# A change to a kernel

A Trainium2 kernel in raw Bass. Each change is traced through the code before it is run; then its result is given, and at the end why.

## The inputs

From the reference program:

~~~python
D_MODEL = 1024
BATCH = 1
SEQ = 512
DEPTH = 2
N_MIXERS = 2
HEAD_DIM = 64
N_Q_HEADS = D_MODEL // HEAD_DIM
N_KV_HEADS = N_Q_HEADS // 4
GROUP = N_Q_HEADS // N_KV_HEADS
ROT_DIM = HEAD_DIM // 4
ROPE_THETA = 500000.0
WINDOW = 128
BLOCK = 128
IDX_HEADS = 8
IDX_DIM = 64
IDX_ROT_DIM = IDX_DIM // 4
TOPK_MAX = 256
D_FF = 4 * D_MODEL
EPS = 1e-6
N_A = (DEPTH + 1) // 2
N_B = DEPTH // 2
QD = N_Q_HEADS * HEAD_DIM
KVD = N_KV_HEADS * HEAD_DIM
A_IN = QD + 2 * KVD
B_SPLITS = [QD, QD + KVD, QD + 2 * KVD, QD + 2 * KVD + IDX_HEADS * IDX_DIM,
            QD + 2 * KVD + IDX_HEADS * IDX_DIM + IDX_DIM]
B_IN = B_SPLITS[-1] + IDX_HEADS
kernel_name = "hybrid_swa_sink_dsa_trunk"
_drawn_inputs = setup_inputs
def setup_inputs(seed: int = 0) -> dict:
    key = jax.random.key(seed)
    ks = jax.random.split(key, 10)
    f32 = jnp.float32
    x = jax.random.normal(ks[0], (BATCH, SEQ, D_MODEL), f32)
    positions = jnp.broadcast_to(jnp.arange(SEQ, dtype=jnp.int32)[None, :], (BATCH, SEQ))
    norm_gains = 1.0 + 0.05 * jax.random.normal(ks[1], (DEPTH, 4, D_MODEL), f32)
    w_mlp_up = jax.random.normal(ks[2], (DEPTH, D_MODEL, D_FF), f32) * D_MODEL ** -0.5
    w_mlp_down = jax.random.normal(ks[3], (DEPTH, D_FF, D_MODEL), f32) * D_FF ** -0.5
    a_w_in = jax.random.normal(ks[4], (N_A, D_MODEL, A_IN), f32) * D_MODEL ** -0.5
    a_w_out = jax.random.normal(ks[5], (N_A, QD, D_MODEL), f32) * QD ** -0.5
    a_sinks = 0.5 * jax.random.normal(ks[6], (N_A, N_Q_HEADS), f32)
    b_w_in = jax.random.normal(ks[7], (N_B, D_MODEL, B_IN), f32) * D_MODEL ** -0.5
    b_w_out = jax.random.normal(ks[8], (N_B, QD, D_MODEL), f32) * QD ** -0.5
    return {"x": x, "positions": positions, "norm_gains": norm_gains,
            "w_mlp_up": w_mlp_up, "w_mlp_down": w_mlp_down,
            "a_w_in": a_w_in, "a_w_out": a_w_out, "a_sinks": a_sinks,
            "b_w_in": b_w_in, "b_w_out": b_w_out}
def setup_inputs(seed=0):
    import zlib
    import numpy as np
    out = dict(_drawn_inputs(seed))
    spreads = {}
    factors = {'a_sinks': 2.935}
    for name, (base, spread) in spreads.items():
        noise = np.random.default_rng([zlib.crc32(name.encode()), seed]).standard_normal(out[name].shape)
        drawn = base * np.exp(spread * noise) if base else spread * noise
        out[name] = __import__('jax').numpy.asarray(drawn.astype(out[name].dtype))
    for name, factor in factors.items():
        out[name] = (out[name] * factor).astype(out[name].dtype)
    return out
~~~

## The kernel

This version passes the check below. Parts that the changes do not touch are left out, as marked.

~~~python
import concourse.bass as bass
from concourse import mybir
from contextlib import ExitStack
P = 128
D, SEQ, DEPTH = 1024, 512, 2
NH, NKV, HD = 16, 4, 64
GROUP = NH // NKV
FF = 4 * D
IDX_HEADS, IDX_DIM = 8, 64
TOPK = min(256, SEQ // 4)
EPS = 1e-6
KT = D // P
NB = SEQ // P
QD, KVD = NH * HD, NKV * HD
# ... lines 15 to 19 left out
UNIT = 4 * 512
# ... lines 21 to 24 left out
KI_COLS = IDX_DIM + IDX_HEADS
# ... lines 26 to 33 left out
U = {"in0": 0, "out0": 6, "mlp0": 10, "qi": 51, "ki": 53, "in1": 54, "out1": 60, "mlp1": 64}
FIRSTS = {"in0": 0, "out0": 3, "mlp0": 5, "qi": 15, "ki": 16, "in1": 16, "out1": 19, "mlp1": 21}
PRODUCTS = (("A11", "B11"), ("S1", "T1"), ("S2", "T2"), ("S4", "B22"), ("A12", "B21"), ("S3", "T3"), ("A22", "T4"))
A_PLACE = (0, 1, 2, 3, 0, 1, 2)
# ... lines 38 to 59 left out
def raw_loads():
    order = [(u, u % 2) for u in range(2, U["mlp0"])]
    for layer in range(DEPTH):
# ... lines 63 to 113 left out
def d_no(layer, what, a, j):
# ... lines 115 to 117 left out
        return 22
    if what == "qi":
        return 19 + j + (j >= 3)
# ... lines 121 to 129 stand in the diff
        order += [("k", 7), ("q", 11), ("q", 12), ("q", 13), ("q", 14)]
    for n in range(-1, 17):
        pts = [("pt", K) for K in pt_of(layer, n - 1)] if 0 <= n - 1 < TURNS else []
        order += pts[:2]
        order += [("q", q_no(layer, c, j)) for c, j in Q_TURN[layer].get(n, ())]
        order += [("h", 2 * layer + 1, j, h) for j in H_TURN[layer].get(n, ()) for h in range(2)]
        order += pts[2:]
    turned = [j for js in H_TURN[layer].values() for j in js]
    order += [("h", 2 * layer + 1, j, h) for j in range(NB) if j not in turned for h in range(2)]
    return order
T_ORDER = (t_order(0), t_order(1))
# ... lines 141 to 146 stand in the diff
def o_bank(layer, pair):
    return (6 - 4 * layer) + pair % 2
def idx_bank(X):
    return (s_bank(1, 0), s_bank(1, 1), o_bank(1, 0), o_bank(1, 1))[X % 4]
# ... lines 151 to 153 left out
    return (2 * ((PARTS * q + i) % 2) + j + 4 * layer) % 8
def down_bank(layer, c, j):
# ... lines 156 to 162 stand in the diff
    with ctx:
        offset = [1280]
        def at(name, shape, dt, off):
            return nc.alloc_sbuf_tensor_at(name, [P] + shape, dt, offset=off)
# ... lines 167 to 174 left out
        def sem(name):
            return ctx.enter_context(nc.semaphore(name))
        X = sb("X", [NB, D])
        regions_at = offset[0]
        regions = [(sb(f"r{n}_hi", [KT, SEQ], f32r), sb(f"r{n}_lo", [KT, SEQ], f32r)) for n in range(2)]
        hid = [[tuple(at(f"hid{n}_{m}_{part}", [4, HALF], f32r, regions_at + 32768 * n + 8192 * m + 4096 * h)
                      for h, part in enumerate(("hi", "lo"))) for m in range(4)] for n in range(2)]
        hid_last = [[tuple(at(f"hid_last{n}_{g}_{part}", [4, SEQ], f32r, regions_at + 32768 * n + 8192 * m)
                           for part, m in (("hi", g), ("lo", 3 - g))) for g in range(2)] for n in range(2)]
        w_raw = sb("w_raw", [2, UNIT])
# ... lines 185 to 190 stand in the diff
        early = [(at(f"early{n}_hi", [UNIT], f32r, big + 16384 * n), at(f"early{n}_lo", [UNIT], f32r, big + 16384 * n + 8192))
                 for n in range(2)]
        kvs_at = offset[0]
        kvs = sb("kvs", [NB, 512])
        ki_hi, ki_lo = sb("ki_hi", [SEQ], f32r), sb("ki_lo", [SEQ], f32r)
        score = sb("score", [NB - 1, SEQ])
# ... lines 197 to 203 left out
        yb_at = offset[0]
# ... lines 205 to 212 left out
        ident = sb("ident", [P + 8])
        inv_freq = ident[:, P:P + HALF_ROT]
        band = sb("band", [2 * P])
        cos_t, sin_t = sb("cos_t", [NB, ROT]), sb("sin_t", [NB, ROT])
        gT = sb("gT", [DEPTH * 4 * KT])
        rope_t, rope_u = at("rope_t", [8, ROT], f32, offset[0]), at("rope_u", [8, ROT], f32, offset[0] + 512)
        offset[0] += 1024
# ... lines 220 to 226 stand in the diff
        own = band[:, P:2 * P]
        half_neg, eps4 = small[:, 0:4], small[:, 4:8]
# ... lines 229 to 231 left out
        sq = small[:, 36:44].rearrange("p (j c) -> p j c", j=NB)
        sq_sum, rs_y = small[:, 44:48], small[:, 52:56]
# ... lines 234 to 246 stand in the diff
        d_done, kv_out, q_out, y_out = sem("d_done"), sem("kv_out"), sem("q_out"), sem("y_out")
        rope_v, k_roped, q_roped = sem("rope_v"), sem("k_roped"), sem("q_roped")
        k_t, k_hi_done, k_lo_done = sem("k_t"), sem("k_hi_done"), sem("k_lo_done")
        q_t, q_hi_done, q_lo_done = sem("q_t"), sem("q_hi_done"), sem("q_lo_done")
        ki_out, ki_tok_t, ki_tok_out, ki_roped, ki_twice_done = (sem("ki_out"), sem("ki_tok_t"), sem("ki_tok_out"),
                                                                 sem("ki_roped"), sem("ki_twice_done"))
        ki_t, ki_hi_done, ki_lo_done, wi_done = sem("ki_t"), sem("ki_hi_done"), sem("ki_lo_done"), sem("wi_done")
        idx_ready, idx_relu, idx_acc, top_v = sem("idx_ready"), sem("idx_relu"), sem("idx_acc"), sem("top_v")
        s_ready, s_masked, sink_put, exp_done = sem("s_ready"), sem("s_masked"), sem("sink_put"), sem("exp_done")
        inv_done, p_done = sem("inv_done"), sem("p_done")
        pt_ready, pt_out, pv_done = sem("pt_ready"), sem("pt_out"), sem("pv_done")
        o_hi_done, o_lo_done = sem("o_hi_done"), sem("o_lo_done")
        sq_done, yg_done, yg_last_done, ms_done, rs_y_done, x_new = (sem("sq_done"), sem("yg_done"), sem("yg_last_done"), sem("ms_done"),
                                                                 sem("rs_y_done"), sem("x_new"))
        msx_v = sem("msx_v")
        tile_done, tile_out = sem("tile_done"), sem("tile_out")
        up_hi_done, up_lo_done, up_used = sem("up_hi_done"), sem("up_lo_done"), sem("up_used")
        part_done, part_out = sem("part_done"), sem("part_out")
        relu_done, half_used, hid_hi_done, hid_lo_done = sem("relu_done"), sem("half_used"), sem("hid_hi_done"), sem("hid_lo_done")
        s_made, t_made, s3_made, t3_made, acc_v = sem("s_made"), sem("t_made"), sem("s3_made"), sem("t3_made"), sem("acc_v")
        a_hi_done, a_lo_done, b_hi_done, b_lo_done = sem("a_hi_done"), sem("a_lo_done"), sem("b_hi_done"), sem("b_lo_done")
        out_in = sem("out_in")
# ... lines 269 to 272 left out
        def in_reg(layer):
            return regions[layer]
# ... lines 275 to 417 left out
        def h_no(norm, j, h):
            return 8 * norm + 2 * j + h
        @block.sync
        def _(sp):
            def fetch(key, src):
                place, _ = RAW[key]
                dst = raw(place).rearrange("p (k n) -> p k n", k=4)
                for a in range(2):
                    sp.dma_start(dst[64 * a:64 * a + 64], src(a)).then_inc(w_in[place], 16)
            def load(u, src):
                sp.wait_ge(*low_of(u - 2))
# ... lines 429 to 436 left out
            def load_out(layer):
                w = b_out if layer else a_out
                for c in range(2):
                    for p in range(2):
                        def src(a):
                            r0 = 512 * p + 256 * a
                            return w[r0:r0 + 256, 512 * c:512 * c + 512].rearrange("(r c) n -> c r n", c=HD)
                        load(U[f"out{layer}"] + 2 * c + p, src)
            def load_gain(norm):
                layer, n = NORMS[norm]
                r0 = (layer * 4 + n) * KT
                if norm > 1:
                    sp.wait_ge(x_new, 8 * (norm - 1))
                v = gains[r0:r0 + KT, :].rearrange("(o k) p -> o (k p)", o=1)
                sp.dma_start(G[:], v.broadcast_to([P, D])).then_inc(post_gain_in, 16)
            def load_mlp(layer):
# ... lines 453 to 463 left out
                sp.wait_ge(x_new, 8 * (2 * layer + 1))
                fetch_down(0, "B22")
                sp.wait_ge(*low_of(up_unit(layer, 0, 2)))
                fetch_down(0, "B12")
                sp.wait_ge(*low_of(up_unit(layer, 0, 3)))
                fetch_down(0, "B11")
                sp.wait_ge(xs_done, 8 * layer + 8)
                fetch_up(1, 0)
                load_gain(2 + 2 * layer)
                for q in range(LAST):
                    n = q + 1
                    sp.wait_ge(*low_of(up_unit(layer, n, 0)))
                    fetch_up(n, 1)
                    sp.wait_ge(*t_of(layer, q, "T1", 1))
                    sp.wait_ge(*t_of(layer, q, "T3", 1))
                    fetch_down(q, "B21")
                    for m in (2, 3):
                        sp.wait_ge(*low_of(up_unit(layer, n, m - 1)))
                        fetch_up(n, m)
                    sp.wait_ge(b_lo_done, part_no(layer, q, 3, 1))
                    sp.wait_ge(*t_of(layer, q, "T3", 1))
                    if n < LAST:
                        fetch_down(n, "B22")
                        sp.wait_ge(*t_of(layer, q, "T4", 1))
                        fetch_down(n, "B11")
                        sp.wait_ge(*low_of(up_unit(layer, n, 3)))
                        fetch_up(n + 1, 0)
                        sp.wait_ge(b_lo_done, part_no(layer, q, 6, 1))
                        fetch_down(n, "B12")
                    else:
                        fetch(down_unit(layer, 0), down_source(n, 0, 0))
                        sp.wait_ge(*t_of(layer, q, "T4", 1))
                        fetch(down_unit(layer, 1), down_source(n, 1, 0))
                        sp.wait_ge(b_lo_done, part_no(layer, q, 5, 1))
# ... lines 498 to 510 stand in the diff
            load_gain(1)
            load_out(0)
            load_mlp(0)
            sp.wait_ge(*low_of(U["qi"] - 3))
            fetch(U["qi"], plain(b_in, 0, QD + 2 * KVD))
            sp.wait_ge(*low_of(U["qi"] - 1))
            fetch(U["qi"] + 1, plain(b_in, 512, QD + 2 * KVD))
# ... lines 518 to 521 left out
            sp.wait_ge(*low_of(u - 2))
            for a in range(2):
                sp.dma_start(dst[64 * a:64 * a + 64], src[64 * a:64 * a + 64]).then_inc(w_in[1], 16)
# ... lines 525 to 531 left out
            for j in range(NB):
                for c in range(2):
                    sp.wait_ge(x_new, 24 + 2 * j + c + 1)
                    sp.dma_start(out[blk(j), 512 * c:512 * c + 512], X[:, j, 512 * c:512 * c + 512]).then_inc(out_in, 16)
            sp.wait_ge(out_in, 16 * 2 * NB)
        @block.gpsimd
        def _(pool):
# ... lines 539 to 569 left out
            def rope_k(layer, j):
                pool.wait_ge(kv_out, 4 * layer + j + 1)
# ... lines 572 to 588 left out
            def gained(norm, j, c):
# ... lines 590 to 594 left out
                else:
                    pool.wait_ge(tile_out, LAYER_TILES * (norm // 2) - 4 + j + 1)
                    if j >= 2:
                        pool.wait_ge(x_new, 8 * (norm - 1) + 2 * (j - 2) + 2)
                    nc.gpsimd.tensor_tensor(yg[:, j % 2, :], v, G[:, 512:1024], ALU.mult).then_inc(yg_done, 1)
            def split_low(u):
# ... lines 601 to 603 left out
                for k in range(4):
                    nc.gpsimd.tensor_tensor(w_l[:, k, :], whole[:, k, :], w_h[:, k, :].bitcast(f32), ALU.subtract).then_inc(out_lo_done, 1)
            def rstd_y(norm, j):
                js = slice(j, j + 1)
                pool.wait_ge(ms_done, 4 * (norm - 1) + j + 1)
                nc.gpsimd.tensor_tensor(rs_y[:, js], sq_sum[:, js], half_neg[:, js], ALU.pow).then_inc(rs_y_done, 1)
            def put_sinks(n):
                p, i, rh = turn(0, n)
                W = width(0, i)
                if n >= 3:
# ... lines 614 to 619 stand in the diff
                pool.wait_ge(xs_done, 8 * layer + 8)
                nc.gpsimd.tensor_tensor(msx, xs, eps4, ALU.add).then_inc(msx_v, 1)
                pool.wait_ge(msx_v, 3 * layer + 1)
# ... lines 623 to 625 left out
            for layer in range(DEPTH):
# ... lines 627 to 677 left out
            for j in range(NB):
                if j < 3:
                    gained(4, j, 1)
# ... lines 681 to 690 stand in the diff
                    act.wait_ge(start_in[4 * u + k], 16)
                    nc.scalar.activation(w_hi[:, u, cs], w_raw[:, u, cs], ACT.Copy, scale=gain(0, 0, 4 * u + k)).then_inc(start_hi_done, 1)
            def split(u):
                whole = raw(RAW[u][0])
                name, n = stage_of(u), u - U[stage_of(u)]
                layer = 1 if u >= U["qi"] else 0
                w_h = w_place(u)[0]
                act.wait_ge(*loaded(u))
                if name[:3] == "mlp" and n < 2:
                    act.wait_ge(pt_ready, PT_AT[16 * (layer + 1)])
                elif u != 2:
                    act.wait_ge(*w_spent(w_before(u)))
                if name[:3] == "out" or name[:3] == "mlp" and mlp_role(layer, u)[0] == "down":
                    last = nc.scalar.activation(w_h, whole, ACT.Copy)
                elif name == "ki":
                    for k in range(KT):
                        cs = slice(k * KI_COLS, (k + 1) * KI_COLS)
                        last = nc.scalar.activation(w_h[:, cs], whole[:, cs], ACT.Copy, scale=gain(1, 0, k))
                else:
                    for k in range(4):
                        cs = slice(512 * k, 512 * k + 512)
                        last = nc.scalar.activation(w_h[:, cs], whole[:, cs], ACT.Copy,
                                                    scale=gain(layer, 2 if name[:3] == "mlp" else 0, 4 * half_no(u) + k))
                last.then_inc(w_hi_done, 1)
            def high(norm, j):
                layer = norm // 2
                for h in range(2):
                    act.wait_ge(h_t, h_no(norm, j, h) + 1)
                    bank = banks[t_bank(layer, ("h", norm, j, h))]
                    nc.scalar.activation(h_place(h_reg(norm)[0], j, h), bank[:].rearrange("p (k n) -> p k n", k=4),
                                         ACT.Copy).then_inc(h_hi, 1)
            squares = {"x": 0, "y": 0}
            waste_free = []
            def x_square(norm, j):
# ... lines 725 to 728 left out
                if norm:
                    act.wait_ge(x_new, 8 * (norm - 1) + 2 * j + 2)
                else:
                    act.wait_ge(x_in[j], 16)
# ... lines 733 to 751 left out
            def kv_scaled(layer, j):
                d = d_no(layer, "in", 0, j)
                act.wait_ge(d_done, d + 1)
                act.wait_ge(rs_x_done, 4 * layer + j + 1)
                nc.scalar.activation(kvs[:, j, :], banks[d_bank(layer, d)][:], ACT.Copy, scale=rs_x[:, j:j + 1]).then_inc(kv_out, 1)
            def q_scaled(layer, c, j):
# ... lines 758 to 764 left out
                if layer and c == 0:
                    nc.scalar.activation(v, bank[:], ACT.Copy, scale=rs_x[:, j:j + 1]).then_inc(q_out, 1)
                else:
                    nc.scalar.activation(v.rearrange("p (r a c) -> p a r c", r=4, a=2), bank[:].rearrange("p (a r c) -> p a r c", a=2, r=4),
                                         ACT.Copy, scale=rs_x[:, j:j + 1]).then_inc(q_out, 1)
            def k_high(layer, j):
                act.wait_ge(k_t, 4 * layer + j + 1)
                nc.scalar.activation(k_hi[:, :, blk(j)], banks[t_bank(layer, ("k", 4 * layer + j))][:, 0:256].rearrange(
                    "p (a n) -> p a n", a=2), ACT.Copy).then_inc(k_hi_done, 1)
            def q_high(layer, qn):
                act.wait_ge(q_t, qn + 1)
                nc.scalar.activation(q_place(q_reg(layer)[0], layer, qn), banks[t_bank(layer, ("q", qn))][:].rearrange(
                    "p (r n) -> p r n", r=4), ACT.Copy).then_inc(q_hi_done, 1)
            def relued(X_):
# ... lines 779 to 782 left out
                nc.scalar.activation(relu[:, X_ % 2, 0:W], banks[idx_bank(X_)][:, 0:W], ACT.Relu).then_inc(idx_relu, 1)
# ... lines 784 to 793 left out
            def pt_copy(layer, K):
# ... lines 795 to 797 left out
                nc.scalar.activation(pt[:, K % PT_PLACES, :], banks[t_bank(layer, ("pt", K))][:], ACT.Copy).then_inc(pt_out, 1)
            def o_high(layer, pair):
                p, i = PAIRS[layer][pair]
                act.wait_ge(pv_done, PT_AT[16 * layer + 2 * pair + 2])
                nc.scalar.activation(q_reg(layer)[0][:, 4 * p:4 * p + 4, blk(i)], banks[o_bank(layer, pair)][:].rearrange(
                    "p (r n) -> p r n", r=4), ACT.Copy).then_inc(o_hi_done, 1)
# ... lines 804 to 847 left out
            def relu_tile(layer, q, t):
# ... lines 849 to 851 left out
                nc.scalar.activation(tmp[:, t % 2, :], banks[hid_bank(layer, q, t)][:], ACT.Relu).then_inc(relu_done, 1)
            def a_high(layer, q, i, a):
# ... lines 854 to 862 left out
                nc.scalar.activation(hid[layer][m][0][:, 2 * a:2 * a + 2, :], a_of(name, a), ACT.Copy).then_inc(a_hi_done, 1)
            def b_high(layer, q, i, a):
# ... lines 865 to 871 left out
                nc.scalar.activation(half_of(w_hi[:, u % 2, :], a), b_of(name, a), ACT.Copy).then_inc(b_hi_done, 1)
# ... lines 873 to 880 left out
            def hid_high(layer, f):
# ... lines 882 to 884 left out
                nc.scalar.activation(hid_parts(layer, f)[0], hid_tile(f), ACT.Copy).then_inc(hid_hi_done, 1)
            def mlp(layer):
# ... lines 887 to 943 left out
                if not layer:
                    act.wait_ge(acc_v, PARTS)
# ... lines 946 to 958 stand in the diff
            nc.scalar.activation(sin_t[:, :, HALF_ROT:ROT], ang[:], ACT.Sin).then_inc(trig, 1)
            nc.scalar.activation(cos_arg[:], ang[:], ACT.Abs).then_inc(trig, 1)
            act.wait_ge(trig, 3)
# ... lines 962 to 979 stand in the diff
            k_high(0, 3)
            attention(0)
# ... lines 982 to 985 left out
            high(1, 2)
# ... lines 987 to 1010 left out
            nc.scalar.activation(ki_raw[0:KI_COLS, :], banks[d_bank(1, d_no(1, "ki", 0, 0))][0:KI_COLS, :], ACT.Copy).then_inc(ki_out, 1)
# ... lines 1012 to 1014 left out
            nc.scalar.activation(ki_hi[:], banks[t_bank(1, ("ki_back",))][:], ACT.Copy).then_inc(ki_hi_done, 1)
# ... lines 1016 to 1058 left out
            high(3, 2)
            high(3, 3)
            split(66)
            split(67)
            mlp(1)
            for j in range(NB):
# ... lines 1065 to 1070 stand in the diff
                    dve.wait_ge(start_hi_done, 4 * u + k + 1)
                    nc.vector.scalar_tensor_tensor(out=w_lo[:, u, cs], in0=w_raw[:, u, cs], scalar=gain(0, 0, 4 * u + k),
                                                   in1=w_hi[:, u, cs].bitcast(f32), op0=ALU.mult, op1=ALU.subtract).then_inc(start_lo_done, 1)
            def split(u):
                whole = raw(RAW[u][0])
                name, n = stage_of(u), u - U[stage_of(u)]
                layer = 1 if u >= U["qi"] else 0
                w_h, w_l = w_place(u)
                dve.wait_ge(w_hi_done, hi_no(u))
                if name[:3] == "out" or name[:3] == "mlp" and mlp_role(layer, u)[0] == "down":
                    last = nc.vector.tensor_tensor(w_l, whole, w_h.bitcast(f32), ALU.subtract)
                elif name == "ki":
                    for k in range(KT):
                        cs = slice(k * KI_COLS, (k + 1) * KI_COLS)
                        last = nc.vector.scalar_tensor_tensor(out=w_l[:, cs], in0=whole[:, cs], scalar=gain(1, 0, k),
                                                              in1=w_h[:, cs].bitcast(f32), op0=ALU.mult, op1=ALU.subtract)
                else:
                    for k in range(4):
                        cs = slice(512 * k, 512 * k + 512)
                        g = gain(layer, 2 if name[:3] == "mlp" else 0, 4 * half_no(u) + k)
                        last = nc.vector.scalar_tensor_tensor(out=w_l[:, cs], in0=whole[:, cs], scalar=g,
                                                              in1=w_h[:, cs].bitcast(f32), op0=ALU.mult, op1=ALU.subtract)
                last.then_inc(w_lo_done, 1)
            def low(norm, j):
                layer = norm // 2
                for h in range(2):
                    dve.wait_ge(h_hi, h_no(norm, j, h) + 1)
                    hi, lo = h_reg(norm)
                    bank = banks[t_bank(layer, ("h", norm, j, h))]
                    nc.vector.tensor_tensor(h_place(lo, j, h), bank[:].rearrange("p (k n) -> p k n", k=4),
                                            h_place(hi, j, h).bitcast(f32), ALU.subtract).then_inc(h_lo, 1)
            def k_low(layer, j):
                dve.wait_ge(k_hi_done, 4 * layer + j + 1)
                nc.vector.tensor_tensor(k_lo[:, :, blk(j)], banks[t_bank(layer, ("k", 4 * layer + j))][:, 0:256].rearrange(
                    "p (a n) -> p a n", a=2), k_hi[:, :, blk(j)].bitcast(f32), ALU.subtract).then_inc(k_lo_done, 1)
            def q_low(layer, qn):
                dve.wait_ge(q_hi_done, qn + 1)
                hi, lo = q_reg(layer)
                nc.vector.tensor_tensor(q_place(lo, layer, qn), banks[t_bank(layer, ("q", qn))][:].rearrange("p (r n) -> p r n", r=4),
                                        q_place(hi, layer, qn).bitcast(f32), ALU.subtract).then_inc(q_lo_done, 1)
            def out_gained(layer, j, c):
# ... lines 1112 to 1114 left out
                if j >= 2:
                    dve.wait_ge(x_new, 8 * (norm - 1) + 2 * (j - 2) + c + 1)
# ... lines 1117 to 1119 left out
            def last_gained():
                dve.wait_ge(tile_out, 2 * LAYER_TILES)
                dve.wait_ge(x_new, 28)
# ... lines 1123 to 1132 left out
            def x_update(norm, j):
# ... lines 1134 to 1143 left out
                for c, v in enumerate(parts):
                    xv = X[:, j, 512 * c:512 * c + 512]
                    nc.vector.scalar_tensor_tensor(out=xv, in0=v, scalar=rs_y[:, j:j + 1], in1=xv, op0=ALU.mult,
                                                   op1=ALU.add).then_inc(x_new, 1)
# ... lines 1148 to 1167 left out
            def o_low(layer, pair):
                p, i = PAIRS[layer][pair]
                hi, lo = (t[:, 4 * p:4 * p + 4, blk(i)] for t in q_reg(layer))
                dve.wait_ge(o_hi_done, 8 * layer + pair + 1)
                nc.vector.tensor_tensor(lo, banks[o_bank(layer, pair)][:].rearrange("p (r n) -> p r n", r=4),
                                        hi.bitcast(f32), ALU.subtract).then_inc(o_lo_done, 1)
# ... lines 1174 to 1283 left out
            def a_low(layer, q, i, a):
                hi, lo = (v[:, 2 * a:2 * a + 2, :] for v in hid[layer][A_PLACE[i]])
# ... lines 1286 to 1363 left out
            def hid_low(layer, f):
                hi, lo = hid_parts(layer, f)
# ... lines 1366 to 1372 left out
            def mlp(layer):
# ... lines 1374 to 1471 left out
                else:
# ... lines 1473 to 1482 left out
                    low(2, 1)
# ... lines 1484 to 1486 left out
                    low(2, 2)
                    x_update(2, 3)
                    split(U["ki"])
# ... lines 1490 to 1503 stand in the diff
                n[0] += 1
                dve.wait_ge(trig_v, n[0])
            dve.wait_ge(const_in, 16)
            dve.wait_ge(pos_in, 16)
            link(nc.vector.tensor_copy(pos_f[:], pos_i[:]))
# ... lines 1509 to 1513 left out
                link(nc.vector.scalar_tensor_tensor(out=ang[:], in0=turns[:], scalar=-c, in1=ang[:], op0=ALU.mult, op1=ALU.add))
            link(nc.vector.tensor_scalar(ang[:], ang[:], PI_IN, -PI_IN, ALU.min, ALU.max))
# ... lines 1516 to 1527 stand in the diff
            dve.wait_ge(setup_g, 5)
            attention(0, lambda n, part: None)
# ... lines 1530 to 1546 left out
            nc.vector.tensor_tensor(ki_lo[:], banks[t_bank(1, ("ki_back",))][:], ki_hi[:].bitcast(f32), ALU.subtract).then_inc(ki_lo_done, 1)
# ... lines 1548 to 1605 left out
        def _(pe):
            t_use = [[], []]
            def t_free(layer, use):
                order = T_ORDER[layer]
# ... lines 1610 to 1612 left out
                if n >= 2:
                    old = order[n - 2]
                    if old[0] == "h":
                        pe.wait_ge(h_lo, h_no(*old[1:]) + 1)
                    elif old[0] == "k":
                        pe.wait_ge(k_lo_done, old[1] + 1)
                    elif old[0] == "q":
                        pe.wait_ge(q_lo_done, old[1] + 1)
                    elif old[0] == "ki_tok":
                        pe.wait_ge(ki_tok_out, 1)
                    elif old[0] == "ki_back":
                        pe.wait_ge(ki_lo_done, 1)
                    else:
                        pe.wait_ge(pt_out, old[1] + 1)
                return banks[t_bank(layer, use)]
            def d_free(layer, d):
# ... lines 1629 to 1635 stand in the diff
                        pe.wait_ge(y_out, old - 11)
                if layer:
                    if old < 20:
                        pe.wait_ge(tile_out, LAYER_TILES - 4)
                    elif old == 22:
                        pe.wait_ge(ki_out, 1)
                    elif old < 24:
                        pe.wait_ge(q_out, 8 + old - 20 - (old > 22) + 1)
                    elif old < 28:
                        pe.wait_ge(kv_out, 4 + old - 24 + 1)
                    elif old < 36:
                        pe.wait_ge(q_out, 11 + old - 28 + 1)
                    else:
                        pe.wait_ge(y_out, 8 + old - 36 + 1)
# ... lines 1650 to 1654 left out
            def dense(u, h, layer, d, xs_, j, ks=(0, 1, 2, 3)):
                hi, lo = halves(w_place(u))
                bank = banks[d_bank(layer, d)] if h or ks[0] else d_free(layer, d)
                for k in ks:
                    xh, xl = xs_[0][:, 4 * h + k, blk(j)], xs_[1][:, 4 * h + k, blk(j)]
                    nc.tensor.matmul(bank[:], xh, hi[:, k, :], start=h == 0 and k == 0, stop=False)
                    nc.tensor.matmul(bank[:], xh, lo[:, k, :], start=False, stop=False)
# ... lines 1662 to 1684 stand in the diff
                if j == 0 and ks[0] == 0:
                    pe.wait_ge(*low_of(u))
                if c == 0:
                    pe.wait_ge(h_lo, h_no(2 * layer, j, h) + 1)
                ins = dense(u, h, layer, d_no(layer, "in", c, j), in_reg(layer), j, ks)
                if ks[-1] < 3:
                    return
                if h:
                    ins.then_inc(d_done, 1)
                elif j == 3:
                    ins.then_inc(first_half_done, 1)
            def qi_work(j, h):
# ... lines 1697 to 1699 left out
                pe.wait_ge(h_lo, h_no(2, j, h) + 1)
# ... lines 1701 to 1703 left out
                elif j == 3:
                    ins.then_inc(first_half_done, 1)
            def ki_work():
                u, d = U["ki"], d_no(1, "ki", 0, 0)
                hi, lo = (t[:, 0:KT * KI_COLS].rearrange("p (k n) -> p k n", k=KT) for t in w_place(u))
                pe.wait_ge(*low_of(u))
                pe.wait_ge(h_lo, h_no(2, 3, 1) + 1)
                bank = d_free(1, d)[0:KI_COLS, :]
                xh, xl = in_reg(1)
# ... lines 1713 to 1715 left out
            def out_work(layer, j, c, h, ks=(0, 1, 2, 3)):
# ... lines 1717 to 1726 left out
                    ins.then_inc(d_done, 1)
                elif j == 3:
# ... lines 1729 to 1738 stand in the diff
                        pe.wait_ge(tile_out, LAYER_TILES - 4)
                    for k in range(4):
                        ins = nc.tensor.transpose(bank[:, blk(k)], X[:, j, blk(4 * h + k)], ident[:, 0:P])
                    ins.then_inc(h_t, 1)
            def keys_turned(layer, j):
                bank = t_free(layer, ("k", 4 * layer + j))
                pe.wait_ge(k_roped, 4 * layer + j + 1)
                for p in range(2):
                    ins = nc.tensor.transpose(bank[:, blk(p)], kvs[:, j, blk(p)], ident[:, 0:P])
                ins.then_inc(k_t, 1)
# ... lines 1749 to 1770 left out
            def index(first):
# ... lines 1772 to 1781 left out
                for a in range(2):
                    rows = slice(64 * a, 64 * a + 64)
# ... lines 1784 to 1789 left out
            def scores(layer, n, rr):
# ... lines 1791 to 1793 left out
                if rr == 0:
                    pe.wait_ge(k_lo_done, 4 * layer + i + 1)
# ... lines 1796 to 1801 stand in the diff
                c0 = 256 * rr if W <= 256 else 0
                pairs = []
                for a in range(2):
                    rows = slice(64 * a, 64 * a + 64)
                    t = 4 * p + 2 * rh + rr
                    pairs.append((banks[s_bank(layer, a)][:, c0:c0 + W], qh[rows, t, blk(i)], ql[rows, t, blk(i)],
                                  k_hi[rows, p, k0:k0 + W], k_lo[rows, p, k0:k0 + W]))
# ... lines 1809 to 1891 left out
            def mlp(layer):
                u0 = U[f"mlp{layer}"]
                norm = 2 * layer + 1
                xs_ = q_reg(layer)
                def up_half(h, half):
                    u = u0 + h
                    hi, lo = halves(w_place(u))
# ... lines 1899 to 1901 left out
                    pe.wait_ge(h_lo, h_no(norm, 2 * half + 1, h) + 1)
                    for n, (k, m) in enumerate((k, m) for k in range(4) for m in range(4)):
# ... lines 1904 to 1909 left out
                        if half and h == 0 and n == 15:
                            ins.then_inc(first_half_done, 1)
                        if h == 1 and k == 3 and m % 2 == 1:
                            ins.then_inc(tile_done, 1)
                def up(q, n):
                    g, h = n // 2, n % 2
                    u = up_unit(layer, q, n)
                    hi, lo = (t[:, u % 2, :].rearrange("p (k n) -> p k n", k=4) for t in (w_hi, w_lo))
                    if q == 0:
                        pe.wait_ge(*low_of(u))
                    order = [(k, m) for k in range(4) for m in range(4)] if q else [(k, m) for m in range(4) for k in range(4)]
                    for k, m in order:
# ... lines 1922 to 1924 left out
                        if h == 0 and k == 0:
                            if q == 0:
                                if m == 0:
                                    pe.wait_ge(y_out, 8 * layer + 8)
                                    pe.wait_ge(pt_out, PT_AT[16 * layer + 16])
                                    pe.wait_ge(h_lo, h_no(norm, 3, 1) + 1)
# ... lines 1931 to 1936 left out
                        elif (k, m) == (3, 3):
                            ins.then_inc(first_half_done, 1)
                        elif q and m == 3:
                            ins.then_inc(up_used, 1)
                def product(q, i):
                    u = part_unit(layer, q, i)
                    hi, lo = (v[:, u % 2, :].rearrange("p (k n) -> p k n", k=4) for v in (w_hi, w_lo))
                    xh, xl = hid[layer][A_PLACE[i]]
# ... lines 1945 to 1962 left out
                def down(c, h, j, ks=(0, 1, 2, 3)):
                    u = down_unit(layer, 2 * c + h)
                    hi, lo = (v[:, u % 2, :].rearrange("p (k n) -> p k n", k=4) for v in (w_hi, w_lo))
# ... lines 1966 to 1973 left out
                    for k in ks:
# ... lines 1975 to 1977 left out
                        xh, xl = (v[:, blk(j)] for v in hid_parts(layer, f))
# ... lines 1979 to 1985 left out
                    elif j == 3:
                        ins.then_inc(first_half_done, 1)
# ... lines 1988 to 2006 left out
                else:
                    new_x(2, 0)
# ... lines 2009 to 2028 stand in the diff
            qi_work(1, 0)
            new_x(2, 2)
            qi_work(1, 1)
            qi_work(2, 0)
            new_x(2, 3)
# ... lines 2034 to 2077 left out
def constants():
    import numpy as np
    c = np.zeros((P, P + 8), np.float32)
    c[:, 0:P] = np.eye(P, dtype=np.float32)
    c[:, P:P + HALF_ROT] = np.float32(500000.0) ** (-np.arange(0, ROT, 2, dtype=np.float32) / np.float32(ROT))
    return c
def kernel(x, positions, norm_gains, w_mlp_up, w_mlp_down, a_w_in, a_w_out, a_sinks, b_w_in, b_w_out):
    import numpy as np
    import concourse.bacc as bacc
# ... lines 2087 to 2094 stand in the diff
        ("consts", constants(), (P, P + 8)),
    ):
        a = np.ascontiguousarray(a).reshape(shape)
        arrays[f"in_{name}"] = a
        args.append(nc.dram_tensor(f"in_{name}", a.shape, mybir.dt.from_np(a.dtype), kind="ExternalInput").ap())
    out = nc.dram_tensor("out", (SEQ, D), mybir.dt.float32, kind="ExternalOutput").ap()
    hybrid_trunk(nc, *args, out)
    r = run_bass_kernel_spmd(nc, [arrays], core_ids=[0])
    return r.results[0]["out"].reshape(1, SEQ, D)
~~~

## The check

Each version is built for the chip and then run in the instruction-level simulator with its race detector on. The run must end, and the outputs must be finite and agree with the reference within bounds. A version can fail by a data race, a semaphore race, a deadlock, NaN or inf, wrong values, a read of memory that it has not written, or a refusal by the build. The simulator fills memory that was never written with NaN and refuses most reads of bytes that still belong to an earlier tile. The race detector takes semaphore waits and drains, with what follows from them, as order. Queue order serves between TensorE's matmuls and transposes, except in the row-tile case below; on another engine it does not order a compute instruction's write after an earlier compute instruction's read, whatever the distance. It also counts as data races, when nothing orders them, two engines on one PSUM bank and 32-partition quadrant, reads included; two matmuls from different row tiles of one tiling mode into one bank and quadrant; and two Pool instructions in which different Q7 cores both read or both write the same 16 partitions, the cores being counted from each operand's start partition. A wait on an engine's compute instruction covers its earlier compute instructions. Most reads of SBUF or PSUM bytes last written under another tensor's name are refused, padding included.

## Change 1, to the kernel above

~~~diff
--- before.py
+++ after.py
@@ -121,9 +121,7 @@
     return 24 + 4 * a + j if what == "in" else 36 + 2 * j + a
 def t_order(layer):
     if not layer:
-        order = [("h", 0, 0, 0), ("h", 0, 0, 1), ("h", 0, 1, 0), ("h", 0, 1, 1),
-                 ("h", 0, 2, 0), ("h", 0, 2, 1), ("h", 0, 3, 0), ("h", 0, 3, 1),
-                 ("k", 0), ("k", 1), ("k", 2), ("k", 3)]
+        order = [("k", 0), ("k", 1), ("k", 2), ("k", 3)]
     else:
         order = [("h", 2, j, h) for j in range(NB) for h in range(2)]
         order += [("q", 8), ("q", 9), ("ki_tok",), ("ki_back",), ("q", 10), ("k", 4), ("k", 5), ("k", 6)]
@@ -141,6 +139,8 @@
 def t_bank(layer, use):
     return 2 + 4 * layer + T_ORDER[layer].index(use) % 2
 def d_bank(layer, d):
+    if not layer and d in (2, 3):
+        return s_bank(0, d - 2)
     return 4 * layer + d % 2
 def s_bank(layer, a):
     return (4 - 4 * layer) + a
@@ -156,7 +156,7 @@
     return ((j if c else j + 4) + 4 * layer) % 8
 def blk(j):
     return slice(j * P, (j + 1) * P)
-def hybrid_trunk(nc, x, positions, gains, w_up, w_down, a_in, a_out, sinks, b_in, b_out, consts, out):
+def hybrid_trunk(nc, x, x_turned, positions, gains, gains_turned, w_up, w_down, a_in, a_out, sinks, b_in, b_out, consts, out):
     f32, f32r, i32 = mybir.dt.float32, mybir.dt.float32r, mybir.dt.int32
     ALU, ACT = mybir.AluOpType, mybir.ActivationFunctionType
     ctx = ExitStack()
@@ -185,6 +185,7 @@
         w_hi, w_lo = sb("w_hi", [2, UNIT], f32r), sb("w_lo", [2, UNIT], f32r)
         big = offset[0]
         probs = sb("probs", [PROB_PLACES, 4, SEQ])
+        xt = at("xt", [KT, SEQ], f32, big)
         k_hi, k_lo = sb("k_hi", [2, SEQ], f32r), sb("k_lo", [2, SEQ], f32r)
         acc = at("acc", [PARTS, 2, 512], f32, big)
         s4 = at("s4", [4, HALF], f32, big + PARTS * 4096)
@@ -220,7 +221,6 @@
         small = sb("small", [192])
         top8 = sb("top8", [NB - 1, 8])
         wi = sb("wi", [NB, IDX_HEADS])
-        g_rows = at("g_rows", [P], f32, yb_at)[0:DEPTH * 4 * KT, :]
         pos_i, pos_f = at("pos_i", [NB], i32, yb_at + 512), at("pos_f", [NB], f32, yb_at + 544)
         ang, turns, cos_arg = (at(name, [NB, HALF_ROT], f32, yb_at + 1024 + 128 * n) for n, name in enumerate(("ang", "turns", "cos_arg")))
         banks = [ctx.enter_context(nc.psum_tensor(f"bank{i}", [P, 512], f32)) for i in range(8)]
@@ -234,13 +234,13 @@
         sink, neg_sink = small[:, 64:80], small[:, 80:96]
         neg_max, row_sum, inv_sum = (small[:, c:c + 12].rearrange("p (s r) -> p s r", s=3) for c in (96, 112, 128))
         x_in = [sem(f"x_in{j}") for j in range(NB)]
+        xt_in = [sem(f"xt_in{k}") for k in range(KT)]
         const_in, pos_in, sink_in, gains_in, post_gain_in = (sem("const_in"), sem("pos_in"), sem("sink_in"), sem("gains_in"),
                                                             sem("post_gain_in"))
         w_in = [sem(f"w_in{n}") for n in range(5)]
         w_hi_done, w_lo_done, first_half_done = sem("w_hi_done"), sem("w_lo_done"), sem("first_half_done")
         start_in, start_hi_done, start_lo_done = [sem(f"start_in{n}") for n in range(8)], sem("start_hi_done"), sem("start_lo_done")
         out_lo_done = sem("out_lo_done")
-        gains_t, gains_out = sem("gains_t"), sem("gains_out")
         setup_v, setup_g, trig_v, trig = sem("setup_v"), sem("setup_g"), sem("trig_v"), sem("trig")
         h_t, h_hi, h_lo = sem("h_t"), sem("h_hi"), sem("h_lo")
         xs_done, xs_added, rs_x_done = sem("xs_done"), sem("xs_added"), sem("rs_x_done")
@@ -498,13 +498,11 @@
                         fetch(down_unit(layer, 2), down_source(n, 0, 1))
                         sp.wait_ge(b_lo_done, part_no(layer, q, 6, 1))
                         fetch(down_unit(layer, 3), down_source(n, 1, 1))
-            for j in range(2):
-                sp.dma_start(X[:, j, :], x[blk(j), :]).then_inc(x_in[j], 16)
-            for u in range(2):
-                for k in range(4):
-                    r0 = 512 * u + P * k
-                    sp.dma_start(w_raw[:, u, 512 * k:512 * k + 512], a_in[r0:r0 + P, QD:QD + 512]).then_inc(start_in[4 * u + k], 16)
-            for j in range(2, NB):
+            for k in range(KT):
+                rows = slice(P * k, P * k + P)
+                sp.dma_start(xt[:, k, :], x_turned[rows, :]).then_inc(xt_in[k], 16)
+                sp.dma_start(w_raw[:, k // 4, 512 * (k % 4):512 * (k % 4) + 512], a_in[rows, QD:QD + 512]).then_inc(start_in[k], 16)
+            for j in range(NB):
                 sp.dma_start(X[:, j, :], x[blk(j), :]).then_inc(x_in[j], 16)
             for n in range(2, 6):
                 load_in(0, n)
@@ -614,6 +612,7 @@
                     pool.wait_ge(pt_ready, PT_AT[n - 2])
                 elif n == 0:
                     pool.wait_ge(setup_v, 3)
+                    pool.wait_ge(h_lo, 8)
                 hs = neg_sink[:, 8 * p:8 * p + 8].rearrange("p (a r) -> p a r", a=2)[:, :, 2 * rh:2 * rh + 2]
                 nc.gpsimd.tensor_copy(probs[:, n % 3, :, W:W + 1].rearrange("p (a r) o -> p a (r o)", a=2), hs).then_inc(sink_put, 1)
             def x_squares(layer):
@@ -681,10 +680,13 @@
                 rstd_y(4, j)
         @block.scalar
         def _(act):
+            act.dma_start(gT[:], gains_turned).then_inc(gains_in, 16)
+            act.dma_start(pos_i[:], positions).then_inc(pos_in, 16)
             act.dma_start(ident[:], consts).then_inc(const_in, 16)
-            act.dma_start(g_rows, gains).then_inc(gains_in, 16)
-            act.dma_start(pos_i[:], positions).then_inc(pos_in, 16)
             act.dma_start(sink, sinks.broadcast_to([P, NH])).then_inc(sink_in, 16)
+            def start_high(k):
+                act.wait_ge(xt_in[k], 16)
+                nc.scalar.activation(in_reg(0)[0][:, k, :], xt[:, k, :], ACT.Copy).then_inc(h_hi, 1)
             def start_split(u, ks):
                 for k in ks:
                     cs = slice(512 * k, 512 * k + 512)
@@ -946,13 +948,12 @@
                     split(U["qi"])
                 for j in range(NB):
                     y_square(norm, j, 0)
-            high(0, 0)
-            act.wait_ge(gains_out, 1)
-            start_split(0, (0, 1))
-            high(0, 1)
-            start_split(0, (2, 3))
+            for k in range(KT):
+                start_high(k)
+                if k == 0:
+                    act.wait_ge(gains_in, 16)
+                start_split(k // 4, (k % 4,))
             x_square(0, 0)
-            start_split(1, range(4))
             x_square(0, 1)
             act.wait_ge(trig_v, TRIG_OPS)
             nc.scalar.activation(sin_t[:, :, 0:HALF_ROT], ang[:], ACT.Sin, scale=-1.0).then_inc(trig, 1)
@@ -962,18 +963,14 @@
             act.wait_ge(setup_v, 2)
             nc.scalar.activation(cos_t[:, :, 0:HALF_ROT], cos_arg[:], ACT.Sin, bias=half_pi, scale=-1.0).then_inc(trig, 1)
             nc.scalar.activation(cos_t[:, :, HALF_ROT:ROT], cos_arg[:], ACT.Sin, bias=half_pi, scale=-1.0).then_inc(trig, 1)
-            kv_scaled(0, 0)
-            high(0, 2)
-            kv_scaled(0, 1)
             x_square(0, 2)
-            high(0, 3)
             x_square(0, 3)
             split(2)
-            kv_scaled(0, 2)
+            for j in range(NB):
+                kv_scaled(0, j)
+            split(3)
             k_high(0, 0)
-            kv_scaled(0, 3)
             k_high(0, 1)
-            split(3)
             q_scaled(0, 1, 0)
             k_high(0, 2)
             q_scaled(0, 1, 1)
@@ -1065,6 +1062,10 @@
                 y_square(4, j, 1)
         @block.vector
         def _(dve):
+            def start_low(k):
+                hi, lo = (t[:, k, :] for t in in_reg(0))
+                dve.wait_ge(h_hi, k + 1)
+                nc.vector.tensor_tensor(lo, xt[:, k, :], hi.bitcast(f32), ALU.subtract).then_inc(h_lo, 1)
             def start_split(u, ks):
                 for k in ks:
                     cs = slice(512 * k, 512 * k + 512)
@@ -1490,14 +1491,11 @@
                     low(2, 3)
             nc.vector.memset(half_pi, PI / 2).then_inc(setup_v, 1)
             nc.vector.memset(ceiling, -NEG).then_inc(setup_v, 1)
-            dve.wait_ge(gains_t, 1)
-            nc.vector.tensor_copy(gT[:], banks[7][:, 0:DEPTH * 4 * KT]).then_inc(gains_out, 1)
-            low(0, 0)
-            dve.wait_ge(gains_out, 1)
-            start_split(0, (0, 1))
-            low(0, 1)
-            start_split(0, (2, 3))
-            start_split(1, range(4))
+            for k in range(KT):
+                start_low(k)
+                if k == 0:
+                    dve.wait_ge(gains_in, 16)
+                start_split(k // 4, (k % 4,))
             n = [0]
             def link(ins):
                 ins.then_inc(trig_v, 1)
@@ -1516,12 +1514,10 @@
             assert n[0] == TRIG_OPS
             dve.wait_ge(sink_in, 16)
             nc.vector.tensor_scalar(neg_sink, sink, -1.0, None, ALU.mult).then_inc(setup_v, 1)
-            low(0, 2)
-            low(0, 3)
             split(2)
+            split(3)
             k_low(0, 0)
             k_low(0, 1)
-            split(3)
             k_low(0, 2)
             k_low(0, 3)
             dve.wait_ge(setup_v, 3)
@@ -1629,7 +1625,7 @@
                 old = d - 2
                 if not layer and old >= 0:
                     if old < 4:
-                        pe.wait_ge(kv_out, old + 1)
+                        pe.wait_ge(kv_out, old - 1)
                     elif old < 12:
                         pe.wait_ge(q_out, old - 3)
                     else:
@@ -1662,23 +1658,21 @@
                     ins = nc.tensor.matmul(bank[:], xl, hi[:, k, :], start=False, stop=h == 1 and k == 3)
                 return ins
             def start_work():
-                for u, order in ((0, ((0, 0), (0, 1), (1, 0), (1, 1), (0, 2), (1, 2), (0, 3), (1, 3))),
-                                 (1, tuple((j, k) for j in range(2) for k in range(4)))):
+                for k in range(KT):
+                    u = k // 4
                     hi, lo = halves(w_place(u))
-                    xs_ = in_reg(0)
-                    for n, (j, k) in enumerate(order):
-                        if (u, n) == (1, 5):
-                            new_x(0, 2)
-                        pe.wait_ge(start_lo_done, 4 * u + k + 1)
-                        if k % 4 == 0:
-                            pe.wait_ge(h_lo, h_no(0, j, u) + 1)
+                    pe.wait_ge(h_lo, k + 1)
+                    pe.wait_ge(start_lo_done, k + 1)
+                    for j in range(NB):
                         bank = banks[d_bank(0, d_no(0, "in", 0, j))]
-                        xh, xl = xs_[0][:, 4 * u + k, blk(j)], xs_[1][:, 4 * u + k, blk(j)]
-                        nc.tensor.matmul(bank[:], xh, hi[:, k, :], start=u == 0 and k == 0, stop=False)
-                        nc.tensor.matmul(bank[:], xh, lo[:, k, :], start=False, stop=False)
-                        ins = nc.tensor.matmul(bank[:], xl, hi[:, k, :], start=False, stop=u == 1 and k == 3)
-                        if u == 1 and k == 3:
+                        xh, xl = (t[:, k, blk(j)] for t in in_reg(0))
+                        nc.tensor.matmul(bank[:], xh, hi[:, k % 4, :], start=k == 0, stop=False)
+                        nc.tensor.matmul(bank[:], xh, lo[:, k % 4, :], start=False, stop=False)
+                        ins = nc.tensor.matmul(bank[:], xl, hi[:, k % 4, :], start=False, stop=k == KT - 1)
+                        if k == KT - 1:
                             ins.then_inc(d_done, 1)
+                    if k == 3:
+                        ins.then_inc(first_half_done, 1)
             def in_work(layer, s, ks=(0, 1, 2, 3)):
                 c, h, j = in_step(layer, s)
                 u = U[f"in{layer}"] + 2 * c + h
@@ -1729,10 +1723,7 @@
                     ins.then_inc(first_half_done, 1)
             def new_x(norm, j):
                 layer = norm // 2
-                if norm:
-                    pe.wait_ge(x_new, 8 * (norm - 1) + 2 * j + 2)
-                else:
-                    pe.wait_ge(x_in[j], 16)
+                pe.wait_ge(x_new, 8 * (norm - 1) + 2 * j + 2)
                 for h in range(2):
                     bank = t_free(layer, ("h", norm, j, h))
                     if norm == 2 and j == 0:
@@ -1796,6 +1787,8 @@
                     pe.wait_ge(q_lo_done, q_no(layer, p + 1, i) + 1)
                     if N:
                         pe.wait_ge(s_masked, 4 * N)
+                    else:
+                        pe.wait_ge(kv_out, 4)
                 elif W > 256:
                     pe.wait_ge(s_masked, 4 * N + 2)
                 qh, ql = q_reg(layer)
@@ -2009,20 +2002,11 @@
                     down(1, 1, 3, (0, 1))
                     new_x(2, 1)
                     down(1, 1, 3, (2, 3))
+            start_work()
             pe.wait_ge(const_in, 16)
-            new_x(0, 0)
-            pe.wait_ge(gains_in, 16)
-            nc.tensor.transpose(banks[7][:, 0:DEPTH * 4 * KT], g_rows, ident[0:DEPTH * 4 * KT, 0:DEPTH * 4 * KT]).then_inc(gains_t, 1)
-            new_x(0, 1)
-            start_work()
-            in_work(0, 4)
-            new_x(0, 3)
-            for s in (6, 5, 7, 8, 9, 10, 11):
+            for s in range(8, 12):
                 in_work(0, s)
-                if s in (5, 7):
-                    keys_turned(0, s // 6)
-                if s in (9, 10):
-                    keys_turned(0, s - 7)
+                keys_turned(0, s - 8)
             attention(0)
             out_tail(0)
             mlp(0)
@@ -2087,8 +2071,10 @@
     from concourse.bass_utils import run_bass_kernel_spmd
     nc = bacc.Bacc("TRN2", target_bir_lowering=False, num_devices=1, dynamic_dma_scratch_size=1024)
     arrays, args = {}, []
+    x_rows, gain_rows = np.asarray(x).reshape(SEQ, D), np.asarray(norm_gains).reshape(DEPTH * 4 * KT, P)
     for name, a, shape in (
-        ("x", x, (SEQ, D)), ("positions", np.asarray(positions).reshape(NB, P).T, (P, NB)), ("norm_gains", norm_gains, (DEPTH * 4 * KT, P)),
+        ("x", x, (SEQ, D)), ("x_turned", x_rows.T, (D, SEQ)), ("positions", np.asarray(positions).reshape(NB, P).T, (P, NB)), ("norm_gains", norm_gains, (DEPTH * 4 * KT, P)),
+        ("gains_turned", gain_rows.T, (P, DEPTH * 4 * KT)),
         ("w_mlp_up", w_mlp_up, (DEPTH, D, FF)), ("w_mlp_down", w_mlp_down, (DEPTH, FF, D)),
         ("a_w_in", a_w_in, (D, QD + 2 * KVD)), ("a_w_out", a_w_out, (QD, D)), ("a_sinks", a_sinks, (1, NH)),
         ("b_w_in", b_w_in, (D, QD + 2 * KVD + IDX_HEADS * IDX_DIM + IDX_DIM + IDX_HEADS)), ("b_w_out", b_w_out, (QD, D)),
~~~

### Trace

1. The hunks in order:
- `t_order(0)` loses eight ("h", 0, …) uses, so ("k", 0) moves from index 8 to 0.
- `d_bank` sends layer 0's d 2 and 3 to `s_bank(0, 0)` and `s_bank(0, 1)`.
- The signature gains `x_turned` and `gains_turned`.
- `xt` [8, 512] f32 is laid at `big`, over `probs`; `g_rows` goes.
- `xt_in[0..7]` arrives; `gains_t` and `gains_out` go.
- SP loads `xt` and the start weights per k, then X.
- Pool's `put_sinks(0)` gains a wait on `h_lo` 8.
- ACT loads `gT` directly, gets `start_high`, and drops its `high(0, j)` calls.
- ACT reorders `kv_scaled`, `split(2)` and `split(3)`.
- DVE gets `start_low` and drops `low(0, j)` and the gains copy.
- `d_free` changes its `kv_out` count.
- `start_work` loops over k, then j.
- `new_x` loses its norm 0 arm; `scores` gains `kv_out` 4.
- PE's opening drops all `new_x(0, …)` calls and the gains transpose.
- The host passes the two turned arrays.

2. Arguments and DMAs. The host list is x, x_turned, positions, norm_gains, gains_turned, and the signature has the same order. `xt[:, k, :]` is [128, 512], and `x_turned[rows, :]` is 128 rows of 512. `gT` has 2·4·8 = 64 columns against (P, 64). `start_in[k]` with k = 5 fills `w_raw[:, 1, 512:1024]`, which is what `start_split(1, (1,))` reads through `start_in[4 * u + k]`. Shapes and counts agree.

3. Does the start data have its writers? ACT waits `xt_in[k]` 16 and writes hi, giving `h_hi` k+1. DVE waits `h_hi` k+1, reads `xt` and hi, writes lo, and gives `h_lo` k+1. DVE's view of the `xt` DMA follows from ACT's wait. PE waits `h_lo` k+1 and `start_lo_done` k+1. For k = 0 that is 1 and 1, for k = 4 it is 5 and 5, and for k = 7 it is 8 and 8. All eight slices reach PE in order. Both engines wait `gains_in` 16 before their first `gain(...)`, so `gT` is ordered too.

4. Can `probs` be written over `xt` while it is read? `xt` takes 8·512·4 = 16384 bytes, that is, probs places 0 and 1. Pool's first sink write now stands behind `pool.wait_ge(h_lo, 8)`. The eighth `h_lo` comes from DVE's last `xt` read, itself after ACT's last through `h_hi` 8. Later Pool turns follow that wait. The remaining exp waits are left out, but PE's scores follow its `h_lo` 8 wait.

5. PSUM. Layer 0's d 0..3 now lie in banks 0, 1, 4, 5. Each is started at k = 0, and k = 1..7 accumulate; the groups lie in four different banks, so no start clears another group's bits. `d_free(0, 4)` has old = 2 and waits `kv_out` 1, the reader of bank 0. d 5 has old = 3 and waits `kv_out` 2, the reader of bank 1. Banks 4 and 5 go to scores, which wait `kv_out` 4 on the branch with N = 0; the condition around that branch is partly left out. The k transposes use banks 2 and 3 with the same parity as before, since eight uses were removed. Bank reuse is covered as far as printed.

6. Weight release. `first_half_done` used to rise for unit 0 at j = 3 in `in_work`. It now rises once, at k = 3 in `start_work`, on the last matmul of j = 3. `d_done` rises four times at k = 7, once for each j. Both totals are kept.

7. Which other counters did the removed calls feed? `high(0, j)` raised `h_hi` eight times, and `start_high` raises it eight times. `low(0, j)` raised `h_lo` eight times, and `start_low` matches. `new_x(0, j)` for four j raised `h_t` twice each by `ins.then_inc(h_t, 1)`, eight in all. Neither `start_high`, `start_low` nor `start_work` raises `h_t`. Does its consumer still count those eight?

8. The consumer is unchanged: `act.wait_ge(h_t, h_no(norm, j, h) + 1)`, with `return 8 * norm + 2 * j + h`. For norm 1, j = 0, h = 0 the wait is `h_t` ≥ 9. The first increment of `h_t` now comes from `new_x(1, 0)` with h = 0 and brings it to 1; the second brings it to 2. In the former version those values were 9 and 10.

9. Could PE run ahead until `h_t` reaches 9? Norm 1 offers at most eight transposes groups, so at most `h_t` = 8. The next would be norm 2, and `new_x(2, …)` waits `x_new` ≥ 8 + 2·0 + 2 = 10, so it needs norm 2's first residual update, after the layer 0 MLP. That MLP waits `h_lo` ≥ `h_no(1, …)` + 1, from 11 upward, and `h_lo` beyond 8 comes only from `low(1, …)` after `high(1, …)`. So ACT waits for PE and PE waits for ACT. PE is in fact caught sooner: by `t_free`, a use two places after an "h" use waits `h_lo` of that earlier use, at least 9.

10. Does anything printed break the cycle? The only printed increment of `h_t` is in `new_x`, and the passing code's total fits exactly: norms 0 to 3 at eight each give 32, and `high(3, 3)` with h = 1 waits 8·3 + 6 + 1 + 1 = 32. The new total would be 24. No printed base value or spare increment fills the missing eight, and left-out lines are the same as in the passing version.

11. Remaining places before that point. ACT runs `split(2)` before the four `kv_scaled`; `kv_scaled(0, j)` waits for `d_done` j+1, which `start_work` gives without unit 2. `keys_turned(0, 0)` waits `k_roped` 1, fed by `kv_out` 1. `keys_turned(0, 2)` waits `k_lo_done` 1; ACT's `k_high(0, 0)` stands after `split(3)`, and the `w_before(3)` line is left out, but units 0 and 1 are both spent within `start_work`. `x_square` no longer depends on PE. `const_in` is waited for before the first `keys_turned`. No earlier stop or race shows.

12. Weighing. The start path, the overlay of `xt` on `probs` and the new banks are ordered by printed waits. The `h_t` ledger is not: ACT's first `high(1, 0)` asks for 9 where at most 8 can come. This holds on every schedule, so the forecast is a hang in layer 0 around the second normalisation's transposes; a race in left-out lines remains a lesser possibility.

Verdict before the run: it deadlocks (chance of passing: 3 in 100).

### Result

The version deadlocked.

~~~text
DeadlockException: Deadlock detected!
simulate(): machine quiescent with 21 timeline(s) still parked — deadlock:
  core 0 I-1393: parked on SemWait { wait: SyncWait { sync_type: semaphore, id: 140, ant_name: Some("h_t"), wait_mode: sem_ge_imm, wait_value: Some(9), wait_reg: None }, receive_overhead_ns: 8 }
  core 0 I-184: parked on SemWait { wait: SyncWait { sync_type: semaphore, id: 123, ant_name: Some("w_lo_done"), wait_mode: sem_ge_imm, wait_value: Some(9), wait_reg: None }, receive_overhead_ns: 0 }
  core 0 I-3468: parked on SemWait { wait: SyncWait { sync_type: semaphore, id: 141, ant_name: Some("h_hi"), wait_mode: sem_ge_imm, wait_value: Some(9), wait_reg: None }, receive_overhead_ns: 7 }
  core 0 I-659: parked on SemWait { wait: SyncWait { sync_type: semaphore, id: 176, ant_name: Some("inv_done"), wait_mode: sem_ge_imm, wait_value: Some(15), wait_reg: None }, receive_overhead_ns: 35 }
  core 0 I-6608: parked on SemWait { wait: SyncWait { sync_type: semaphore, id: 142, ant_name: Some("h_lo"), wait_mode: sem_ge_imm, wait_value: Some(9), wait_reg: None }, receive_overhead_ns: 12 }
[cut]
~~~

## Trying a fix

Step 8 found this fault. I-1393 is ACT's `high(1, 0)` at `h_t` 9; the parks at `h_hi` 9 and `h_lo` 9 follow it. A repair can restore the base of eight: `start_work` can give one `h_t` per slice, which keeps every later count, including any left-out one.

~~~diff
--- before.py
+++ after.py
@@ -1667,5 +1667,7 @@
                         bank = banks[d_bank(0, d_no(0, "in", 0, j))]
                         xh, xl = (t[:, k, blk(j)] for t in in_reg(0))
-                        nc.tensor.matmul(bank[:], xh, hi[:, k % 4, :], start=k == 0, stop=False)
+                        ins = nc.tensor.matmul(bank[:], xh, hi[:, k % 4, :], start=k == 0, stop=False)
+                        if j == 0:
+                            ins.then_inc(h_t, 1)
                         nc.tensor.matmul(bank[:], xh, lo[:, k % 4, :], start=False, stop=False)
                         ins = nc.tensor.matmul(bank[:], xl, hi[:, k % 4, :], start=False, stop=k == KT - 1)
~~~

The eight slices bring `h_t` to 8 before `new_x(1, 0)`, so its first increment gives 9 again and `high(3, 3)` finds 32. All increments come from PE in program order, so 9 cannot arrive before that transpose. The matmul chosen carries no other increment, so `d_done` and `first_half_done` keep theirs. The remaining risk is a second fault in the later layers, or in left-out lines such as the place `x_square` writes. That risk looks modest. Chance of passing: 84 in 100.

The patched version passed the check.

The patched version passed; it was not run on a chip. The run confirms that eight increments of `h_t` were missing and that eight from `start_work` fill the gap. The patch cures the fault and adds no wait. Its eight are stand-ins: they mark slices, not transposes. The other place to mend is the wait in `high`, lowered by eight. Whether any left-out line also waits on `h_t` stays open.

## Why change 1 failed

The rule comes from the code: `high` counts `h_t` from the start of the kernel, so each threshold must be reachable by the increments that remain. Before the change the norm 0 transposes in `new_x` supplied the base that `h_no` assumes. The debugging page of the Trainium skill lists unsatisfiable semaphore waits as a cause of hangs, so a chip would hang too (not run).

The trace in hindsight. Steps 7 to 10 decided it, and recounted, all four hold. The stop that step 9 predicted for PE through `t_free` fits the message, though it names no engine. Step 5 rested partly on a left-out condition around `kv_out` 4, step 4 left the exp waits open, and step 11 left `w_before(3)` unread. The patched version differs only in eight added `h_t` increments and passes, which settles them for the simulator's check, not for the chip.

To carry over. When a change removes calls that raised a cumulative semaphore, recount every remaining absolute threshold on it; here `h_hi` and `h_lo` got replacement increments while `h_t` did not, and the eight counted for norm 0 stayed in its wait.
